# A change to a kernel

A Trainium2 kernel in Tile. Each change is traced through the code before it is run; then its result is given, and at the end why.

## The inputs

From the reference program:

~~~python
D_MODEL = 1024
BATCH = 1
SEQ = 256
DEPTH = 2
GRID_W = 64
CTX_LEN = 256
NORM_EPS = 1e-6
N_MOD = 6
D_RNN = 1024
LRU_HEADS = 16
LRU_BW = D_RNN // LRU_HEADS
LRU_C = 8.0
CONV_W = 4
CONV_LEFT = 2
RET_HEADS = 8
RET_DK = 64
RET_DV = 128
RET_CHUNK = 128
ATT_HEADS = 16
ATT_KV_HEADS = 4
ATT_HD = 64
ATT_WIN = 128
ATT_BLOCK = 128
ROPE_BASE = 10000.0
N_GROUPS = 4
EXPERTS_PER_GROUP = 8
N_EXPERTS = N_GROUPS * EXPERTS_PER_GROUP
TOP_K = 2
D_EXPERT = 512
MOE_BLOCK = 128
N_BRANCHES = 3
IN_SPLITS = (D_RNN, D_RNN, RET_HEADS * RET_DK, RET_HEADS * RET_DK, RET_HEADS * RET_DV,
             RET_HEADS * RET_DV, ATT_HEADS * ATT_HD, ATT_KV_HEADS * ATT_HD, ATT_KV_HEADS * ATT_HD,
             N_BRANCHES * D_MODEL)
D_IN = sum(IN_SPLITS)
CTX_STATE_PARTS = (0, 3, 4, 7, 8)
kernel_name = 'hybrid_lru_retention_swa_hmoe_dit'
~~~

The reference program's inputs, by name, type and shape:

~~~text
x: float32 [1, 256, 1024]
c: float32 [1, 1024]
ctx: float32 [1, 256, 1024]
c_ctx: float32 [1024]
w_mod: float32 [2, 1024, 6144]
b_mod: float32 [2, 6144]
norm1_g: float32 [2, 1024]
norm2_g: float32 [2, 1024]
w_in: float32 [2, 1024, 9728]
lru_conv_w: float32 [2, 4, 1024]
lru_conv_b: float32 [2, 1024]
lru_wa: float32 [2, 2, 16, 64, 64]
lru_ba: float32 [2, 2, 1024]
lru_wx: float32 [2, 2, 16, 64, 64]
lru_bx: float32 [2, 2, 1024]
lru_lambda: float32 [2, 2, 1024]
ret_lambda: float32 [2, 2, 8]
attn_sink: float32 [2, 16]
w_branch_a: float32 [2, 1024, 1024]
w_branch_b: float32 [2, 1024, 1024]
w_branch_c: float32 [2, 1024, 1024]
w_out: float32 [2, 1024, 1024]
router_group_w: float32 [2, 1024, 4]
router_group_b: float32 [2, 4]
router_expert_w: float32 [2, 1024, 32]
router_expert_b: float32 [2, 32]
expert_w_gate: float32 [2, 32, 1024, 512]
expert_w_up: float32 [2, 32, 1024, 512]
expert_w_down: float32 [2, 32, 512, 1024]
final_norm_g: float32 [1024]
~~~

## The kernel

This version passes the check below. Parts that the changes do not touch are left out, as marked.

~~~python
import collections
import math
from contextlib import ExitStack
import numpy as np
import concourse.bass as bass
import concourse.tile as tile
from concourse import mybir
from concourse._compat import with_exitstack
F32 = mybir.dt.float32
F32R = mybir.dt.float32r
I32 = mybir.dt.int32
AF = mybir.ActivationFunctionType
ALU = mybir.AluOpType
AX = mybir.AxisListType
P = 128
D = 1024
KT = D // P
SEG = 256
DEPTH = 2
EPS = 1e-6
D_IN = 9728
C_AX, C_AY, C_BQ, C_BK, C_BV, C_BG, C_CQ, C_CK, C_CV, C_GATE = (
    0, 1024, 2048, 2560, 3072, 4096, 5120, 6144, 6400, 6656)
NE = 32
DE = 512
CAP = 64
NEG = -1e30
RET_ORDER = [[[], [], [], [], ["k0", "q0", "v0", "g0", "v1", "g1", "k1", "q1", "v2", "g2", "v3", "g3"]],
             [["k0"], ["v0"], ["v1"], ["k1"], ["q0", "g0", "g1", "q1", "v2", "g2", "v3", "g3"]]]
RET_ORDER = [[[(s[0], int(s[1])) for s in part] for part in parts] for parts in RET_ORDER]
def _const_table():
    f32 = np.float32
    cols, at = [], {}
    def put(name, a):
        a = np.asarray(a, f32).reshape(P, -1)
        at[name] = (sum(c.shape[1] for c in cols), a.shape[1])
        cols.append(a)
    def inv(dim):
        return (f32(10000.0) ** (-(np.arange(0, dim, 2, dtype=f32) / f32(dim)))).astype(f32)
# ... lines 40 to 43 left out
    base = np.where((dd < 32)[:, None], row[None, :], col[None, :]).astype(f32)
    def rot(half):
        r = np.zeros((P, P), f32)
        for m in range(P):
            if m % (2 * half) < half:
                r[m + half, m] = -1.0
            else:
                r[m - half, m] = 1.0
        return r
    for x, ang, half in (("r", pos[None, :] * inv(64)[dd % 32][:, None], 32),
                         ("a", base * inv(32)[dd % 16][:, None], 16)):
# ... lines 55 to 70 left out
def body(ctx: ExitStack, tc: tile.TileContext, A, cst, at, out):
    nc = tc.nc
    sb = ctx.enter_context(tc.tile_pool(name="sb", bufs=1))
    psp = ctx.enter_context(tc.tile_pool(name="psp", bufs=8, space=bass.MemoryType.PSUM))
    BUFS = {"uT": 4, "yhl": 4, "y32": 2, "mg": 2, "raw": 2, "ws": 6, "dc": 1, "t4": 7, "t2": 11, "da": 1}
    SIZE = {"uT": 2048, "yhl": 2048, "y32": 2048, "mg": 2048, "raw": 2048, "ws": 1024, "dc": 2048, "t4": 1024,
            "t2": 512, "da": 640}
    cnt = [0]
    def T(tag, shape, dt=F32, name=None):
        cnt[0] += 1
        n = int(np.prod(shape[1:]))
        if tag in BUFS:
            assert n <= SIZE[tag], (tag, shape)
            return sb.tile(list(shape), dt, tag=tag, bufs=BUFS[tag], name=f"{name or tag}_{cnt[0]}",
                           padded_shape=[P, *shape[1:]] if shape[0] != P else None)
        return sb.tile(list(shape), dt, tag=tag, name=f"{name or tag}_{cnt[0]}")
    def S(shape, dt=F32, name="sm", bufs=2):
        cnt[0] += 1
        return sb.tile(list(shape), dt, tag=name, bufs=bufs, name=f"{name}_{cnt[0]}")
    def PS(shape, name="ps"):
        cnt[0] += 1
        return psp.tile(list(shape), F32, tag="ps", bufs=8, name=f"{name}_{cnt[0]}")
    act, dve, pool, pe = nc.scalar, nc.vector, nc.gpsimd, nc.tensor
    NCOL, NDR, NDA = cst.shape[1], at["cosa"][0], at["id"][0]
    cs = sb.tile([P, NCOL - NDA], F32, tag="cst", name="cst")
    nc.sync.dma_start(cs, cst[:, NDA:])
    dcs = {}
    def load_tables():
        dcs["r"] = T("dc", [P, NDR], name="dcr")
        nc.sync.dma_start(dcs["r"], cst[:, :NDR])
        dcs["a"] = T("da", [P, at["am"][0] - NDR], name="dca")
        nc.sync.dma_start(dcs["a"], cst[:, NDR:at["am"][0]])
    def load_mask():
        am = T("t2", [P, 2, P], name="am")
        nc.sync.dma_start(am, cst[:, at["am"][0]:NDA].rearrange("p (t n) -> p t n", t=2))
        dve.tensor_copy(amr, am)
    def C(name):
        o, n = at[name]
        if o >= NDA:
            return cs[:, o - NDA:o - NDA + n]
        return dcs["r"][:, o:o + n] if o < NDR else dcs["a"][:, o - NDR:o - NDR + n]
    amr = sb.tile([P, 2, P], F32R, tag="amr", name="amr")
    ident = C("id")
    identr = sb.tile([P, P], F32R, tag="identr", name="identr")
    dve.tensor_copy(identr, ident)
    ones = sb.tile([P, P], F32, tag="ones", name="ones")
    dve.memset(ones, 1.0)
    mhalf = sb.tile([P, 16], F32, tag="mhalf", name="mhalf")
    dve.memset(mhalf, -0.5)
    def rsqrt(dst, src, scale, n):
        pool.tensor_scalar(dst, src, scale, EPS, op0=ALU.mult, op1=ALU.add)
        pool.tensor_tensor(dst, dst, mhalf[:, :n].rearrange("p (a b) -> p a b", b=dst.shape[2])
                           if len(dst.shape) == 3 else mhalf[:, :n], op=ALU.pow)
    hd = tc.dram_tile([SEG, D], F32, name="h_dram")
    def src_rows(L, t):
        if L == 0:
            return A["ctx"][0, t * P:(t + 1) * P] if t < 2 else A["x"][0, (t - 2) * P:(t - 1) * P]
        return hd[(t - 2) * P:(t - 1) * P]
    class Dense:
        def __init__(self, seq):
            self.seq, self.at, self.raws, self.parts = seq, 0, {}, {}
        def load(self, upto):
            for i in range(len(self.raws), min(upto + 1, len(self.seq))):
                w2d, c0 = self.seq[i]
                self.raws[i] = T("raw", [P, 8, 256])
                nc.sync.dma_start(self.raws[i], w2d[:, c0:c0 + 256].rearrange("(k p) n -> p k n", p=P))
        def split(self, upto):
            for i in range(len(self.parts), min(upto + 1, len(self.seq))):
                self.load(i)
                raw, his, los = self.raws[i], [], []
                for kh in range(2):
                    hi = T("ws", [P, 4, 256], F32R, name="whi")
                    lo = T("ws", [P, 4, 256], F32R, name="wlo")
                    act.copy(hi, raw[:, 4 * kh:4 * kh + 4])
                    dve.tensor_sub(lo, raw[:, 4 * kh:4 * kh + 4], hi.bitcast(F32))
                    his.append(hi)
                    los.append(lo)
                self.parts[i] = his, los
        def ahead(self):
            self.load(self.at + 1)
            self.split(self.at)
        def step(self):
            i = self.at
            self.at += 1
            self.split(i)
            self.load(i + 2)
            self.split(i + 1)
            return self.parts[i]
        def T(self, x, n0, n1):
            xhi, xlo = x
            his, los = self.step()
            ps = [PS([P, n1 - n0], "pT") for _ in range(2)]
            for kh in range(2):
                for j in range(2):
                    for k in range(4):
                        kk = 4 * kh + k
                        wh, wl = his[kh][:, k, j * P:(j + 1) * P], los[kh][:, k, j * P:(j + 1) * P]
                        pe.matmul(ps[j], wh, xhi(kk)[:, n0:n1], start=kk == 0, stop=False)
                        pe.matmul(ps[j], wh, xlo(kk)[:, n0:n1], start=False, stop=False)
                        pe.matmul(ps[j], wl, xhi(kk)[:, n0:n1], start=False, stop=kk == 7)
                    tick()
            return ps
# ... lines 173 to 215 left out
    def dense_list(L):
# ... lines 217 to 222 left out
        def br(x, nm):
            return [s for dc in range(4) for s in ((w, C_GATE + D * x + 256 * dc), (A[nm][L], 256 * dc))]
        def cq(g):
            return [(w, C_CQ + 256 * g)]
# ... lines 227 to 229 left out
        return seq + [(A["w_out"][L], 256 * n) for n in range(4)]
    dns = [Dense(dense_list(L)) for L in range(DEPTH)]
    sT = sb.tile([P, 8, 32], F32, tag="sT", name="sT")
    dve.memset(sT, 0.0)
    craw = S([P, 2, 8], name="craw", bufs=1)
    nc.sync.dma_start(craw[:, 0], A["c"].rearrange("b (p k) -> p (b k)", k=8))
# ... lines 236 to 238 left out
    dve.scalar_tensor_tensor(cth, cth, 1.0, craw, op0=ALU.add, op1=ALU.mult)
    dve.tensor_scalar(sT[:, :, 0:2].rearrange("p k m -> p m k"), cth, 0.5, None, op0=ALU.mult)
    hs = {}
    for t in range(4):
        hs[t] = T("t4", [P, D], name="h0")
        nc.sync.dma_start(hs[t], src_rows(0, t))
    def load_mod0(i, half, kq, tag):
        w = T(tag, [P, 4, 512], name="wmod")
        nc.sync.dma_start(w, A["w_mod"][0, :, i * D + 512 * half:i * D + 512 * half + 512]
                          .rearrange("(p k) n -> p k n", k=8)[:, 4 * kq:4 * kq + 4])
        return w
    def load_mod(L, i, kq, tag):
        w = T(tag, [P, 2, D], name="wmod")
        nc.sync.dma_start(w, A["w_mod"][L, :, i * D:(i + 1) * D]
                          .rearrange("(p k) n -> p k n", k=8)[:, 2 * kq:2 * kq + 2])
        return w
    def load_bias(L, i):
        bt = T("t2", [P, SEG], name="bmod")
        pool.memset(bt, 0.0)
        for m in range(2):
            src = A["b_mod"][L, i * D:(i + 1) * D]
            if L == 0 and i < 2:
                nc.sync.dma_start(bt[m::32, :].rearrange("g (h n) -> g h n", h=2),
                                  src.rearrange("(h g n) -> g h n", h=2, g=4))
            else:
                nc.sync.dma_start(bt[m::32, :], src.rearrange("(g n) -> g n", g=4))
        return bt
    wmod, bmod = {}, {}
    rows, lam_all = [T("t2", [96, P], name="rows") for _ in range(DEPTH)], T("t2", [P, 64], name="lam")
    sinkb = sb.tile([P, 32], F32, tag="sinkb", name="sinkb")
    def load_small(n):
        if n == 2:
            for dst, nm in ((lam_all[:, 32:64], "ret_lambda"), (sinkb, "attn_sink")):
                nc.sync.dma_start(dst, bass.AP(tensor=A[nm].tensor, offset=A[nm].offset, ap=[[0, P], [1, 32]]))
            return
        L = 0 if n < 2 else 1
        for o, nr, nm in (((0, 8, "norm1_g"), (8, 32, "lru_conv_w"), (40, 8, "lru_conv_b")) if n == 0 else
                          ((48, 16, "lru_ba"), (64, 16, "lru_bx"), (80, 16, "lru_lambda")) if n == 1 else
                          ((0, 8, "norm1_g"), (8, 32, "lru_conv_w"), (40, 8, "lru_conv_b"), (48, 16, "lru_ba"),
                           (64, 16, "lru_bx"), (80, 16, "lru_lambda"))):
            src = A[nm][L] if len(A[nm].shape) == 2 else A[nm][L].rearrange("j d -> (j d)")
            nc.sync.dma_start(rows[L][o:o + nr, :], src.rearrange("(r c) -> r c", c=P))
    for n, tag in enumerate(["yhl"] * 4 + ["y32"] * 2 + ["mg"] * 2):
        half, i, kq = n // 4, 1 - n // 2 % 2, n % 2
        wmod[i, half, kq] = load_mod0(i, half, kq, tag)
        if n in (0, 2):
            bmod[1 - n // 2] = load_bias(0, 1 - n // 2)
        if n < 4:
            load_small(n)
        if n in (3, 5):
            dns[0].load(n // 2 - 1)
    vec = []
    for L in range(DEPTH):
        ps = PS([P, 96])
        pe.transpose(ps, rows[L], ident[:96, :96])
        vt = sb.tile([P, 96], F32, tag=f"vec{L}", name=f"vec{L}")
        dve.tensor_copy(vt, ps)
        dve.tensor_scalar(vt[:, 48:80], vt[:, 48:80], 0.5, None, op0=ALU.mult)
        dve.tensor_copy(lam_all[:, 16 * L:16 * L + 16], vt[:, 80:96])
        vec.append(vt)
    sp = sb.tile([P, 64], F32, tag="sp", name="sp")
    if True:
        mx, ab, kf, r, e, w = (T("t2", [P, 64], name=f"spx{i}") for i in range(6))
        ki = T("t2", [P, 64], I32, name="spi")
        MAGIC = 12582912.0
        dve.tensor_scalar(mx, lam_all, -1.0, 0.0, op0=ALU.mult, op1=ALU.max)
        dve.scalar_tensor_tensor(ab, lam_all, -1.0, lam_all, op0=ALU.mult, op1=ALU.max)
        dve.tensor_scalar(ab, ab, 87.0, None, op0=ALU.min)
        dve.tensor_scalar(kf, ab, 1.0 / math.log(2.0), MAGIC, op0=ALU.mult, op1=ALU.add)
        dve.tensor_scalar(kf, kf, -MAGIC, None, op0=ALU.add)
        hi = 0.693145751953125
        dve.scalar_tensor_tensor(r, kf, -hi, ab, op0=ALU.mult, op1=ALU.add)
        dve.scalar_tensor_tensor(r, kf, -(math.log(2.0) - hi), r, op0=ALU.mult, op1=ALU.add)
        act.activation(e, r, AF.Exp, scale=-0.25)
        dve.tensor_mul(e, e, e)
        dve.tensor_mul(e, e, e)
        dve.tensor_scalar(ki, kf, -8388608.0, 127 * 8388608.0, op0=ALU.mult, op1=ALU.add)
        dve.tensor_mul(e, e, ki.bitcast(F32))
        dve.tensor_scalar(r, e, 2.0, None, op0=ALU.add)
        dve.reciprocal(r, r)
        dve.tensor_mul(e, e, r)
        dve.tensor_mul(r, e, e)
        dve.tensor_scalar(w, r, 1.0 / 17, None, op0=ALU.mult)
        for n in (15, 13, 11, 9, 7, 5, 3):
            dve.scalar_tensor_tensor(w, w, 1.0 / n, r, op0=ALU.add, op1=ALU.mult)
        dve.scalar_tensor_tensor(w, w, 1.0, e, op0=ALU.add, op1=ALU.mult)
        dve.scalar_tensor_tensor(sp, w, 2.0, mx, op0=ALU.mult, op1=ALU.add)
    spm = sb.tile([P, 2, 32], F32, tag="spm", name="spm")
    dve.tensor_scalar(spm[:, 0], sp[:, :32], -2.0, None, op0=ALU.mult)
    dve.tensor_scalar(spm[:, 1], sp[:, :32], -4.0, None, op0=ALU.mult)
    nsp = sb.tile([P, 32], F32, tag="nsp", name="nsp")
    dve.tensor_scalar(nsp, sp[:, 32:64], -1.0, None, op0=ALU.mult)
    mod_d = [[tc.dram_tile([2, D], F32, name=f"modd{L}_{i}") for i in range(6)] for L in range(DEPTH)]
    modT = [[None] * 6 for _ in range(DEPTH)]
    def mod_vec(L, i):
        ps = PS([P, SEG], "psmod")
        bt = None
        for kq in range(4):
            w = load_mod(L, i, kq, "mg")
            for k in range(2):
                for g in range(4):
                    pe.matmul(ps[32 * g:32 * g + 32], sT[:, 2 * kq + k], w[:, k, g * SEG:(g + 1) * SEG],
                              start=(kq == 0 and k == 0), stop=(kq == 3 and k == 1), tile_position=(0, 32 * g))
            if kq == 2:
                bt = load_bias(L, i)
            yield
        mr = T("t2", [P, SEG], name="modrow")
        dve.tensor_add(mr, ps, bt)
        yield
        if i < 2:
            pt = PS([P, 2, P], "pst")
            for c in range(2):
                pe.transpose(pt[:, c], mr[:, c * P:(c + 1) * P], ident)
            mt = S([P, 2, 4, 2], name=f"modT{i}", bufs=2)
            dve.tensor_copy(mt.rearrange("p m g c -> p c g m"),
                            pt.rearrange("p c (g x) -> p c g x", g=4)[:, :, :, 0:2])
            modT[L][i] = mt.rearrange("p m g c -> p m (g c)")
        else:
            for m in range(2):
                nc.sync.dma_start(mod_d[L][i][m].rearrange("(g n) -> g n", g=4), mr[m::32, :])
        yield
    def mod_half(i, half):
        ps = PS([P, P], "psmod")
        for kq in range(2):
            w = wmod.pop((i, half, kq))
            for k in range(4):
                for g in range(4):
                    pe.matmul(ps[32 * g:32 * g + 32], sT[:, 4 * kq + k], w[:, k, g * P:(g + 1) * P],
                              start=kq + k == 0, stop=kq == 1 and k == 3, tile_position=(0, 32 * g))
        mr = T("t2", [P, P], name="modrow")
        dve.tensor_add(mr, ps, bmod[i][:, half * P:(half + 1) * P])
        pt = PS([P, P], "pst")
        pe.transpose(pt, mr, ident)
        if half == 0:
            modT[0][i] = S([P, 2, 8], name=f"modT{i}", bufs=2)
        dve.tensor_copy(modT[0][i][:, :, 4 * half:4 * half + 4].rearrange("p m g -> p g m"),
                        pt.rearrange("p (g x) -> p g x", g=4)[:, :, 0:2])
    def bcast(dst, dram_row):
        nc.sync.dma_start(dst, bass.AP(tensor=dram_row.tensor, offset=dram_row.offset, ap=[[0, P], [1, D]]))
    soon, pend, fills, ticks, rate = collections.deque(), collections.deque(), [iter(())], [0], [1.0]
    def tick():
        ticks[0] += 1
        while soon:
            soon.popleft()()
        for _ in range(int(ticks[0] * rate[0]) - int((ticks[0] - 1) * rate[0])):
            if pend:
                pend.popleft()()
        if ticks[0] % 4:
            next(fills[0], None)
    def drain():
        while soon:
            soon.popleft()()
        while pend:
            pend.popleft()()
    def staged(units, step):
        rows = collections.defaultdict(list)
        for u, stages in enumerate(units):
            for off, order, fn in stages:
                rows[u * step + off].append((order, u, fn))
        return [[f for _, _, f in sorted(rows[n], key=lambda r: r[:2])] for n in range(min(rows), max(rows) + 1)]
    def push(rows):
        for fs in rows:
            pend.append(lambda fs=fs: [f() for f in fs])
    def split(dst_hi, dst_lo, src):
        act.copy(dst_hi, src)
        dve.tensor_sub(dst_lo, src, dst_hi.bitcast(F32))
    def rope_T(ps, scale, n0, kind, name, then=None, dst=None):
        x = T("t2", [P, 512], name=name) if dst is None else dst
        act.activation(x[:, n0:], ps, AF.Copy, scale=scale)
        def rest():
            pr = PS([P, SEG], "prot")
            pe.matmul(pr, C("rot" + kind), x[:, SEG:], start=True, stop=True)
            tmp = T("t2", [P, SEG], name="rtmp")
            dve.tensor_mul(tmp, pr, C("sin" + kind))
            dve.tensor_mul(x[:, SEG:], x[:, SEG:], C("cos" + kind))
            dve.tensor_add(x[:, SEG:], x[:, SEG:], tmp)
            if then:
                then(x)
        soon.append(rest)
        return x
    def rms_scale(x, junk):
        ss = S([P, 1], name="ss", bufs=4)
        act.activation(junk, x, AF.Square, accum_out=ss)
        rs = S([P, 1], name="rs", bufs=4)
        rsqrt(rs, ss, 1.0 / D, 1)
        return rs
    def norm1(L, hs):
        vt = vec[L]
        xs = {}
        xt = [T("uT", [P, 2, D], name="xn") for _ in range(2)]
        rs = {}
        for t in range(5):
            if t < 4:
                xs[t] = xt[t // 2][:, t % 2]
                rs[t] = rms_scale(hs[t], xs[t])
            if t:
                if (t - 1 < 2) if L else t % 2:
                    act.activation(xs[t - 1], hs[t - 1], AF.Copy, scale=rs[t - 1])
                else:
                    dve.tensor_scalar(xs[t - 1], hs[t - 1], rs[t - 1], None, op0=ALU.mult)
        hi, lo = [], []
        for _ in range(2):
            hi.append(T("uT", [P, 4, 512], F32R, name="uhi"))
            lo.append(T("uT", [P, 4, 512], F32R, name="ulo"))
        us, early = {}, modT[L][0] is None
        pss = [PS([P, 4, P], "psu") for _ in range(8)]
        for t in range(4):
            for k in range(8):
                pe.transpose(pss[k][:, t], xs[t][:, k * P:(k + 1) * P], ident)
        for k in range(8):
            us[k] = pss[k]
            if early:
                us[k] = T("t2", [P, 4, P], name="u")
                (act.copy if k % 2 else dve.tensor_copy)(us[k], pss[k])
        a1 = S([P, 2, 8], name="a1")
        def modulate(half, n):
            if early:
                for i in (1, 0):
                    mod_half(i, half)
            s1, ck = modT[L][0], slice(4 * half, 4 * half + n)
            dve.scalar_tensor_tensor(a1[:, :, ck], modT[L][1][:, :, ck], 1.0, vt[:, None, ck].to_broadcast([P, 2, n]),
                                     op0=ALU.add, op1=ALU.mult)
            for k in range(4 * half, 4 * half + n):
                u = us[k] if early else T("t2", [P, 4, P], name="u")
                act.activation(u[:, 0:2], us[k][:, 0:2], AF.Identity, scale=a1[:, 1, k:k + 1], bias=s1[:, 1, k:k + 1])
                dve.tensor_scalar(u[:, 2:4], us[k][:, 2:4], a1[:, 0, k:k + 1], s1[:, 0, k:k + 1],
                                  op0=ALU.mult, op1=ALU.add)
                split(hi[k // 4][:, k % 4], lo[k // 4][:, k % 4], u.rearrange("p t n -> p (t n)"))
        modulate(0, 4 if early else 8)
        if early:
            dns[0].between = lambda: modulate(1, 4)
        return (lambda k: hi[k // 4][:, k % 4]), (lambda k: lo[k // 4][:, k % 4])
    lru_w = {}
    def load_lru_w(L, c):
        wb = lru_w[L, c] = T("t4", [P, 2, 4, P], name="lruw")
        pool.memset(wb, 0.0)
        for di in range(2):
            for ty, nm in enumerate(("lru_wa", "lru_wx")):
                for par in range(2):
                    nc.sync.dma_start(
                        wb[64 * par:64 * par + 64, :, 2 * di + ty, 64 * par:64 * par + 64],
                        A[nm][L, di, 4 * c + par:4 * c + 4:2].rearrange("k i j -> i k j"))
    def lru(L, dn, u, q0, between):
        vt = vec[L]
        y = [T("y32", [P, 4, 512], name="ya") for _ in range(2)]
        for c in range(4):
            lru_block(L, dn, u, q0, vt, y, c)
            between(c)
        return y
    def lru_block(L, dn, x, q0, vt, y, c):
        wb = lru_w.pop((L, c))
        if c < 3:
            load_lru_w(L, c + 1)
        px, py = dn.first(x) if dn.at == 0 and q0 == 0 else (dn.T(x, 0, 512), None)
        us = []
        for kk in range(2):
            k = 2 * c + kk
            u = T("t2", [P, 2, SEG], name="lu")
            pxv = px[kk].rearrange("p (s n) -> p s n", s=2)
            act.activation(u, pxv, AF.Identity, scale=vt[:, 8 + 16 + k:8 + 16 + k + 1], bias=vt[:, 40 + k:41 + k])
            for j in (0, 1, 3):
                s = j - 2
                a, b = max(0, -s), SEG - max(0, s)
                dve.scalar_tensor_tensor(u[:, :, a:b], pxv[:, :, a + s:b + s], vt[:, 8 + 8 * j + k:9 + 8 * j + k],
                                         u[:, :, a:b], op0=ALU.mult, op1=ALU.add)
            us.append(u.rearrange("p s n -> p (s n)"))
        st = {}
        def gates(kk, di):
            if not st:
                tags = ("yhl", "mg", "mg") if L and c % 2 else ("yhl",) * 3
                st.update((n, T(tag, [P, 4, 512], name="l" + n)) for n, tag in zip("TQG", tags))
            Tt, Q, G = st["T"], st["Q"], st["G"]
            k, i4, uf = 2 * c + kk, 2 * kk + di, us[kk]
            zr, zi = PS([P, 512], "zr"), PS([P, 512], "zi")
            pe.matmul(zr, wb[:, kk, 2 * di], uf, start=True, stop=True)
            pe.matmul(zi, wb[:, kk, 2 * di + 1], uf, start=True, stop=True)
            tr = T("t2", [P, 512], name="tr")
            act.activation(tr, zr, AF.Tanh, scale=0.5, bias=vt[:, 48 + 8 * di + k:49 + 8 * di + k])
            o = 16 * L + 8 * di + k
            act.activation(Tt[:, i4], tr, AF.Tanh, scale=spm[:, 0, o:o + 1], bias=spm[:, 0, o:o + 1])
            act.activation(Q[:, i4], tr, AF.Exp, scale=spm[:, 1, o:o + 1], bias=spm[:, 1, o:o + 1])
            dve.scalar_tensor_tensor(Q[:, i4], Q[:, i4], 1.0, Tt[:, i4], op0=ALU.add, op1=ALU.mult)
            ti = T("t2", [P, 512], name="ti")
            act.activation(ti, zi, AF.Tanh, scale=0.5, bias=vt[:, 64 + 8 * di + k:65 + 8 * di + k])
            dve.scalar_tensor_tensor(G[:, i4], ti, 1.0, uf, op0=ALU.add, op1=ALU.mult)
        py = py or dn.T(x, q0, 512)
# ... lines 525 to 535 left out
        def root():
            act.activation(st["T"], st["T"], AF.Sqrt, scale=-1.0)
# ... lines 538 to 561 left out
    def retention(L, dn, x, q0):
# ... lines 563 to 567 left out
        def table(h):
            of, ob = 16 * L + h, 16 * L + 8 + h
            lgf, spb = nsp[:, of:of + 1], sp[:, 32 + ob:33 + ob]
            tab = H[h]["tab"] = T("t4", [P, 2, 384], name="rtab")
            ta, tb = T("t2", [P, 256], name="rta"), T("t2", [P, 384], name="rtb")
            dve.scalar_tensor_tensor(ta, z[:, 256:512], lgf, mf, op0=ALU.mult, op1=ALU.add)
# ... lines 574 to 583 left out
        def score(h, jt):
            d, r = H[h], slice(64 * (h % 2), 64 * (h % 2) + 64)
            if jt == 0:
                d["sA"] = T("t2" if L else "t4", [P, 2, 512 - q0], name="rsA")
            ps = PS([P, 512], "prs")
            pe.matmul(ps[:, q0:], d["k"][r, jt * P:(jt + 1) * P], d["q"][r, q0:], start=True, stop=True)
            o = P - P * jt
            dve.tensor_mul(d["sA"][:, jt].rearrange("p (s n) -> p s n", n=SEG),
                           ps.rearrange("p (s n) -> p s n", s=2)[:, s0:], d["tab"][:, s0:, o:o + SEG])
        def score_lat(h):
            d, r = H[h], slice(64 * (h % 2), 64 * (h % 2) + 64)
            sB = d["sB"] = T("t2", [P, 2, SEG], name="rsB")
            ps = PS([P, 2, SEG], "prs2")
            for jt in range(2):
                pe.matmul(ps[:, jt], d["k"][r, SEG + jt * P:SEG + (jt + 1) * P], d["q"][r, SEG:], start=True, stop=True)
            for jt in range(2):
                o = P - P * jt
                dve.tensor_mul(sB[:, jt], ps[:, jt], d["tab"][:, 0, o:o + SEG])
        def value(h, ts):
            d, hh = H[h], h % 2
            if "py" not in d:
                d["py"] = PS([P, 4, P], "pry")
            for t in ts:
                ops = [(d["sA"][:, jt, (t - t0) * P:(t - t0 + 1) * P], jt) for jt in range(2)]
                if t >= 2:
                    ops += [(d["sB"][:, jt, (t - 2) * P:(t - 1) * P], 2 + jt) for jt in range(2)]
                for n, (sc, kt) in enumerate(ops):
                    pe.matmul(d["py"][:, t], sc, d["v"][:, kt, hh * P:(hh + 1) * P], start=n == 0, stop=n == len(ops) - 1)
# ... lines 612 to 625 left out
        def put(h):
            d, hh = H[h], h % 2
            if "y" not in st:
                st["y"] = [T("y32", [P, 4, 512], name="yb") for _ in range(2)]
            pt = PS([P, 4, P], "pryT")
            for t in range(t0, 4):
                pe.transpose(pt[:, t], d["sg"][:, t - t0, hh * P:(hh + 1) * P], ident)
            act.activation(st["y"][h // 4][:, h % 4, q0:], pt[:, t0:].rearrange("p t n -> p (t n)"), AF.Copy, scale=0.5)
        groups = [(0, 1), (2,), (3,)] if q0 == 0 else [(2,), (), (3,)]
        rows = staged([[(-1, 9, lambda h=h: table(h)), (0, 0, lambda h=h: score(h, 0)), (1, 0, lambda h=h: score(h, 1)),
# ... lines 636 to 638 left out
        K, Q, V = {}, {}, {}
        def keys(c):
            pk = dn.T(x, 0, 512)
            kt = T("t4", [P, 2, 512], name="rk2") if L else [T("t2", [P, 512], name="rk") for _ in range(2)]
            for i in range(2):
                K[2 * c + i] = rope_T(pk[i], 0.125, 0, "r", "rk", dst=kt[:, i] if L else kt[i])
        def queries(c):
            pq = dn.T(x, q0, 512)
            for i in range(2):
                Q[2 * c + i] = rope_T(pq[i], 1.0, q0, "r", "rq")
        def values(pr):
            V[pr] = T("t4", [P, 4, 256], name="rv")
            for b, ps in enumerate(dn.N(x, 0, 4)):
                act.copy(V[pr][:, 2 * b:2 * b + 2], ps)
        def gates(pr):
            sg = T("t2", [P, 2, 256], name="rg") if L else T("t4", [P, 4, 256], name="rg")
            for b, ps in enumerate(dn.N(x, t0, 4)):
                o = sg[:, 2 * b:2 * b + 2]
                act.activation(o, ps, AF.Tanh, scale=0.5)
                dve.scalar_tensor_tensor(o, o, 1.0, ps, op0=ALU.add, op1=ALU.mult)
            for hh in range(2):
                H[2 * pr + hh].update(k=K[pr], q=Q[pr], v=V[pr], sg=sg)
            n = 6 if pr else 7
            push(rows[:n] if pr < 3 else rows)
            del rows[:n]
        run = {"k": keys, "q": queries, "v": values, "g": gates}
        def early(c):
            for op, i in RET_ORDER[L][c]:
                run[op](i)
        def late(steps):
            for n, (op, i) in enumerate(RET_ORDER[L][4]):
                run[op](i)
                if n == (3 if L else 1):
                    push(steps)
            return st
        return early, late
    def attention(L, dn, x, q0):
        t0 = q0 // P
        pk = dn.T(x, 0, 512)
        ks, ys, Q = [], {}, [None] * 4
        def stack(kr, i):
# ... lines 680 to 682 left out
            else:
                kk = [T("t4", [P, 2, 512], F32R, name="ak2") for _ in range(2)]
            for g in range(2):
                r, o = slice(64 * g, 64 * g + 64), slice(64 - 64 * g, 128 - 64 * g)
# ... lines 687 to 691 left out
        for i in range(2):
            rope_T(pk[i], 1.0, 0, "a", "ak", lambda kr, i=i: stack(kr, i))
        v = T("t4", [P, 4, 256], name="av")
        for b, ps in enumerate(dn.N(x, 0, 4)):
            act.copy(v[:, 2 * b:2 * b + 2], ps)
        def score(d, g, hg, ts):
# ... lines 698 to 701 left out
            for i, t in enumerate(ts):
                o = ps[:, i * n:(i + 1) * n]
                qt = q[:, t * P:(t + 1) * P]
                pe.matmul(o, qt, ks[g][:, 0, :n], start=True, stop=False)
                pe.matmul(o, qt, ks[g][:, 1, :n], start=False, stop=t < 2)
                if t >= 2:
                    m = SEG + P if t == 2 else SEG
                    pe.matmul(o[:, m:m + P], identr, amr[:, t - 2], start=False, stop=True)
            mx, ng, e = (S([P, 2], name=nm, bufs=4) for nm in ("amx", "ang", "aes"))
            d["s"], d["e"] = S([P, 2], name="asum", bufs=4), e
# ... lines 712 to 719 left out
        def scale(d, ts):
            nt, pr, e = len(ts), d["p"], d["e"]
            dve.tensor_add(e[:, :nt], e[:, :nt], d["s"][:, :nt])
            dve.reciprocal(e[:, :nt], e[:, :nt])
            for i in range(nt):
                n = 512 // nt
                dve.tensor_scalar(pr[:, i * n:(i + 1) * n], pr[:, i * n:(i + 1) * n], e[:, i:i + 1], None, op0=ALU.mult)
        def flip(d, on_act):
            pt = PS([P, 4, P], "pat")
            for j in range(4):
                pe.transpose(pt[:, j], d["p"][:, j * P:(j + 1) * P], ident)
            d["pT"] = T("t2", [P, 4, P], name="apT")
            if on_act:
                act.copy(d["pT"], pt)
            else:
                dve.tensor_copy(d["pT"], pt)
        def value(G, pTs, g, hg):
            if hg == 0:
                G["py"] = PS([P, 4, P], "pay")
            nk = len(pTs[0])
            for kt in range(nk):
                for i in range(2):
                    pe.matmul(G["py"][64 * i:64 * i + 64, hg], v[:, kt, g * 64:g * 64 + 64], pTs[i][kt],
                              start=kt == 0, stop=kt == nk - 1, tile_position=(0, 64 * i))
        def put(G, g, s):
            if "y" not in ys:
# ... lines 746 to 757 left out
        def unit(d, g, hg, ts, more):
            units.append([(0, 0, lambda: score(d, g, hg, ts)), (1, 3, lambda: scale(d, ts)),
                          (2, 2, lambda n=len(units): flip(d, n % 2 == 0))] + more)
        for g in range(4):
            for s in range(q0 // SEG, 2):
                G = {}
                for hg in range(4):
                    ds = [{} for _ in range(1 if s == 0 else 2)]
                    def val(G=G, ds=ds, g=g, hg=hg, s=s):
                        value(G, [[ds[0]["pT"][:, 2 * i + kt] for kt in range(2)] for i in range(2)] if s == 0
                              else [[d["pT"][:, kt] for kt in range(4)] for d in ds], g, hg)
# ... lines 769 to 777 left out
        def parts(qr, res):
            q = T("t4", [P, 2, 512], F32R, name="aq2")
            for hh in range(2):
                r, o = slice(64 * hh, 64 * hh + 64), slice(64 - 64 * hh, 128 - 64 * hh)
                act.copy(q[r, hh, q0:], qr[r, q0:])
                dve.tensor_sub(q[o, hh, q0:], qr[r, q0:], q[r, hh, q0:].bitcast(F32))
            res.append(q)
        def query(g):
            pq = dn.T(x, q0, 512)
            Q[g] = []
            for i in range(2):
                rope_T(pq[i], 0.125, q0, "a", "aq", lambda qr: parts(qr, Q[g]))
            push(rows[per * g:per * g + per] if g < 3 else rows[per * g:])
        return ys, query
    def split_y(y, q0, tag="yhl"):
        res = {}
        def part(k):
            if not res.get(k // 4):
                res[k // 4] = [T(tag[k // 4] if isinstance(tag, tuple) else tag, [P, 4, 512], F32R, name="y" + nm)
                               for nm in ("hi", "lo")]
            hi, lo = res[k // 4]
            yy = y() if callable(y) else y
            tc.keep_in_program_order(act.copy(hi[:, k % 4, q0:], yy[k // 4][:, k % 4, q0:]))
            dve.tensor_sub(lo[:, k % 4, q0:], yy[k // 4][:, k % 4, q0:], hi[:, k % 4, q0:].bitcast(F32))
        get = (lambda k: res[k // 4][0][:, k % 4]), (lambda k: res[k // 4][1][:, k % 4])
        return get, [[lambda k=k: part(k), lambda k=k: part(k + 1)] for k in range(0, 8, 2)]
    def gate(dn, u, q0):
        ths = []
        for p in dn.T(u, q0, 512):
            th = T("t2", [P, 512 - q0], name="gth")
            act.activation(th, p, AF.Tanh, scale=0.5)
            ths.append(th)
        return ths
    def product(x, dc, dn, y, ths, q0, mg):
        pb = dn.T(y, q0, 512)
        for j in range(2):
            d = 2 * dc + j
            dst = mg[d // 4][:, d % 4, q0:]
            if x == 0:
                dve.scalar_tensor_tensor(dst, ths[j], 1.0, pb[j], op0=ALU.add, op1=ALU.mult)
            else:
                dve.scalar_tensor_tensor(ths[j], ths[j], 1.0, pb[j], op0=ALU.add, op1=ALU.mult)
                dve.tensor_add(dst, dst, ths[j])
    def out_proj(L, dn, mm, q0, ex):
# ... lines 822 to 825 left out
        a2 = T("mg", [P, 2, D], name="a2")
        g2 = T("t4", [P, D], name="g2")
        bcast(g2, A["norm2_g"][L])
        for m in range(2 if L == 0 else 1):
# ... lines 830 to 832 left out
        for t in range(t0, 4):
            hs[t] = T("t4", [P, D], name="h")
            nc.sync.dma_start(hs[t], src_rows(L, t))
        if L == 0:
            v01 = T("uT", [P, 2, D], name="v01")
            vs = {t: v01[:, t] for t in range(2)}
        vs.update((t, T("t4", [P, D], name="v")) for t in (2, 3))
        for nch in range(4):
            ps = dn.N(mm, t0, 4)
# ... lines 842 to 852 left out
    def onehot(R, qd, NTL):
        OH = T("ws", [P, NTL, 4, CAP], F32R, name="OH")
        dve.tensor_tensor(OH, C("io")[:, None, None, :].to_broadcast([P, NTL, 4, CAP]),
                          R[:, :, 4 * qd:4 * qd + 4].unsqueeze(3).to_broadcast([P, NTL, 4, CAP]), op=ALU.is_equal)
        return OH
    def norm2_router(L, hs, vs, q0, ex):
        t0 = q0 // P
        NTL = 4 - t0
# ... lines 861 to 863 left out
        da = T("da", [P, 288 + 2 * NTL * NE], name="rt")
        wr = da[:, :288].rearrange("p (k n) -> p k n", k=8)
        W, R = (da[:, 288 + i * NTL * NE:288 + (i + 1) * NTL * NE].rearrange("p (t n) -> p t n", t=NTL) for i in range(2))
        nc.sync.dma_start(wr[:, :, 0:4], A["router_group_w"][L].rearrange("(k p) n -> p k n", p=P))
        nc.sync.dma_start(wr[:, :, 4:36], A["router_expert_w"][L].rearrange("(k p) n -> p k n", p=P))
        br = S([P, 36], name="br", bufs=1)
# ... lines 870 to 875 left out
        lg = T("t2", [P, NTL, 36], name="lg")
        junk = T("t4", [P, D], name="junk")
        for t in range(t0, 4):
            rs = rms_scale(hs[t], junk)
            dve.scalar_tensor_tensor(vs[t], vs[t], rs, s2[:, 1 if t < 2 else 0], op0=ALU.mult, op1=ALU.add)
        pl = PS([P, NTL, 36], "plg")
        for tl in range(NTL):
            vT = []
            for kh in range(2):
                ps = PS([P, 4, P], "pvT")
                for k in range(4):
                    kk = 4 * kh + k
                    pe.transpose(ps[:, k], vs[t0 + tl][:, kk * P:(kk + 1) * P], ident)
                vT.append(T("t2", [P, 4, P], name="vT"))
                (dve.tensor_copy if kh and L else act.copy)(vT[kh], ps)
            for k in range(8):
                pe.matmul(pl[:, tl], vT[k // 4][:, k % 4], wr[:, k], start=k == 0, stop=k == 7)
# ... lines 893 to 895 left out
        def t3(n, name, tag=None):
            return T("t2", [P, NTL, n], name=name) if tag else S([P, NTL, n], name=name, bufs=1)
        def first_max(val, n, name):
            mx = t3(1, name + "m")
            dve.tensor_reduce(mx, val, axis=AX.X, op=ALU.max)
            eq = t3(n, name + "e")
            dve.tensor_tensor(eq, val, mx.to_broadcast([P, NTL, n]), op=ALU.is_equal)
            cand = t3(n, name + "c")
            io = C("io")[:, None, :n].to_broadcast([P, NTL, n])
            dve.scalar_tensor_tensor(cand, eq, -1000.0, io, op0=ALU.mult, op1=ALU.add)
            mn = t3(1, name + "n")
            dve.tensor_reduce(mn, cand, axis=AX.X, op=ALU.min)
            dve.tensor_tensor(eq, cand, mn.to_broadcast([P, NTL, n]), op=ALU.is_equal)
            return eq, mx
# ... lines 910 to 925 left out
        M = T("t2", [P, NTL + 1, NE], name="M")
        dve.memset(M[:, NTL], 0.0)
        dve.tensor_add(M[:, :NTL], M1, M2)
        pr = PS([P, NTL + 1, NE], "prk")
        pe.matmul(pr, C("lt"), M, start=True, stop=False)
        for s in range(NTL):
            n = NTL - s
            pe.matmul(pr[:, s + 1:], ones, M[:, s:s + 1].to_broadcast([P, n, NE]), start=False, stop=s == NTL - 1)
        dve.scalar_tensor_tensor(R, pr[:, :NTL], 1.0, M[:, :NTL], op0=ALU.add, op1=ALU.mult)
        OH = onehot(R, 0, NTL)
        RT = T("t2", [NE, NTL, P], F32R, name="RT")
        pt = PS([NE, NTL, P], "pRT")
        for tl in range(NTL):
            pe.transpose(pt[:, tl], R[:, tl], ident)
        act.copy(RT, pt)
        ct = S([P, NE], name="ct", bufs=1)
        dve.tensor_copy(ct, pr[:, NTL])
# ... lines 943 to 973 left out
        V = t3(NE, "V", 1)
# ... lines 975 to 987 left out
        def __init__(self, L, slots, extra):
            self.L, self.slots, self.extra, self.tiles = L, slots, extra, []
            self.seq = [(e0 + g, kind, kh) for e0 in range(0, NE, 2) for kind in ("gate", "up", "down")
                        for kh in range(2) for g in range(2)]
        def tag(self, i):
            n = len(self.slots)
            if i < n:
                return self.slots[i]
            return "mg" if i < n + self.extra else self.slots[(i - self.extra) % n]
        def load(self, n):
            for i in range(len(self.tiles), min(n, len(self.seq))):
                e, kind, kh = self.seq[i]
                src = A["expert_w_" + kind][self.L, e]
                rows = src.shape[0] // 2
                w = T(self.tag(i), [P, rows // P, src.shape[1]], name="we")
                nc.sync.dma_start(w, src[rows * kh:rows * kh + rows].rearrange("(k p) n -> p k n", p=P))
                self.tiles.append(w)
        def pair(self, p):
            self.load(12 * p + 12)
            t = self.tiles[12 * p:12 * p + 12]
            return {(kind, g): t[4 * i + g:4 * i + 4:2] for i, kind in enumerate(("gate", "up", "down"))
                    for g in range(2)}
    def swiglu(pg, pu, wsl, n):
        th = T("t2", [P, DE], name="mth")
        act.activation(th[:n], pg[:n], AF.Tanh, scale=0.5)
        dve.scalar_tensor_tensor(th[:n], th[:n], 1.0, pg[:n], op0=ALU.add, op1=ALU.mult)
        hh = T("t2", [P, DE], name="mh")
        dve.scalar_tensor_tensor(hh[:n], th[:n], wsl[:n], pu[:n], op0=ALU.mult, op1=ALU.mult)
        return hh
    def moe(L, r, ex, hs):
# ... lines 1018 to 1020 left out
        if L:
            m5 = [T("t4", [P, D], name="mod5") for _ in range(NTL // 2)]
            for m in range(NTL // 2):
                bcast(m5[m], mod_d[L][5][m])
        ex.load(12)
        for qd in range(NE // 4):
# ... lines 1027 to 1029 left out
            OH = r["OH"] if qd == 0 else onehot(R, qd, NTL)
# ... lines 1031 to 1046 left out
            for pi in range(2):
# ... lines 1048 to 1056 left out
                sel = S([NE, 2, CAP], F32R, name="sel", bufs=2)
                dve.tensor_copy(sel, ident[:NE, e0:e0 + 2].unsqueeze(2).to_broadcast([NE, 2, CAP]))
                pe.matmul(prb, sel.rearrange("e g s -> e (g s)"), RT.rearrange("e t n -> e (t n)"),
                          start=True, stop=True)
                OHT = T("t2", [P, NTL * P], F32R, name="OHT")
                dve.tensor_scalar(OHT, prb, C("ip"), None, op0=ALU.is_equal)
                last = e0 == NE - 2
                if e0 == NE - 4 and L == 0:
                    m5 = [T("ws", [P, D], name="mod5") for _ in range(NTL // 2)]
                    for m in range(NTL // 2):
# ... lines 1067 to 1074 left out
                for kind in ("gate", "up"):
                    ps = PS([P, DE], "p" + kind)
                    for k in range(8):
                        for g in range(2):
                            o = pi * P + 64 * g
                            pe.matmul(ps[64 * g:64 * g + 64], xT[k // 4][:, k % 4, o:o + 64],
                                      wts[kind, g][k // 4][:, k % 4], start=k == 0, stop=k == 7,
                                      tile_position=(0, 64 * g))
                    pgu[kind] = ps
                hh = swiglu(pgu["gate"], pgu["up"], wsl, P)
# ... lines 1085 to 1118 left out
    def moe_rest(L, r, acc):
        NTL, vh, vl, V12, w12 = r["NTL"], r["vh"], r["vl"], r["V12"], r["w12"]
        base = S([P, 1], name="base", bufs=1)
        dve.memset(base, 0.0)
        nblk = nc.values_load(r["ni"][0:1, 0:1], min_val=0, max_val=NTL * P * 2 // CAP)
        with tc.For_i(0, nblk, 1):
# ... lines 1125 to 1150 left out
            OHT = T("t2", [CAP, NTL, P], F32R, name="xOHT")
# ... lines 1152 to 1199 left out
    def mod_steps():
        for L, i in [(0, 2), (0, 4), (0, 3), (0, 5)] + [(1, i) for i in range(6)]:
            yield from mod_vec(L, i)
    fills[0] = mod_steps()
    for L in range(DEPTH):
# ... lines 1205 to 1212 left out
        early, late = retention(L, dn, u, q0)
# ... lines 1214 to 1217 left out
        for _ in fills[0]:
            pass
        mg = [T("mg", [P, 4, 512], name="mg") for _ in range(2)]
# ... lines 1221 to 1262 left out
_INS = ['x', 'c', 'ctx', 'c_ctx', 'w_mod', 'b_mod', 'norm1_g', 'norm2_g', 'w_in', 'lru_conv_w', 'lru_conv_b',
# ... lines 1264 to 1266 left out
def kernel(**inputs):
# ... lines 1268 to 1274 left out
    for name in _INS:
        a = _np.ascontiguousarray(inputs[name])
        arrays[f"in_{name}_dram"] = a
        aps[name] = nc.dram_tensor(f"in_{name}_dram", a.shape, _mybir.dt.from_np(a.dtype), kind="ExternalInput").ap()
    table, at = _const_table()
    arrays["in_const_dram"] = table
    cst = nc.dram_tensor("in_const_dram", table.shape, _mybir.dt.from_np(table.dtype), kind="ExternalInput").ap()
    out = nc.dram_tensor("out_0_dram", (1, SEG, D), F32, kind="ExternalOutput").ap()
# ... lines 1283 to 1287 left out
~~~

## The check

Each version is built for the chip and then run in the instruction-level simulator with its race detector on. The run must end, and the outputs must be finite and agree with the reference within bounds. A version can fail by a data race, a semaphore race, a deadlock, NaN or inf, wrong values, a read of memory that it has not written, or a refusal by the build. The simulator fills memory that was never written with NaN and refuses most reads of bytes that still belong to an earlier tile. Tile gives a tile its slot at its first write; tiles of one tag take their slots in the order in which the code first writes them, while other ready work may be reordered; a deadlock over slots is found when the kernel is built.

## Change 1, to the kernel above

~~~diff
--- before.py
+++ after.py
@@ -288,7 +288,7 @@
         if n in (3, 5):
             dns[0].load(n // 2 - 1)
     vec = []
-    for L in range(DEPTH):
+    def vectors(L):
         ps = PS([P, 96])
         pe.transpose(ps, rows[L], ident[:96, :96])
         vt = sb.tile([P, 96], F32, tag=f"vec{L}", name=f"vec{L}")
@@ -297,7 +297,9 @@
         dve.tensor_copy(lam_all[:, 16 * L:16 * L + 16], vt[:, 80:96])
         vec.append(vt)
     sp = sb.tile([P, 64], F32, tag="sp", name="sp")
-    if True:
+    spm = sb.tile([P, 2, 32], F32, tag="spm", name="spm")
+    nsp = sb.tile([P, 32], F32, tag="nsp", name="nsp")
+    def softplus():
         mx, ab, kf, r, e, w = (T("t2", [P, 64], name=f"spx{i}") for i in range(6))
         ki = T("t2", [P, 64], I32, name="spi")
         MAGIC = 12582912.0
@@ -323,11 +325,9 @@
             dve.scalar_tensor_tensor(w, w, 1.0 / n, r, op0=ALU.add, op1=ALU.mult)
         dve.scalar_tensor_tensor(w, w, 1.0, e, op0=ALU.add, op1=ALU.mult)
         dve.scalar_tensor_tensor(sp, w, 2.0, mx, op0=ALU.mult, op1=ALU.add)
-    spm = sb.tile([P, 2, 32], F32, tag="spm", name="spm")
-    dve.tensor_scalar(spm[:, 0], sp[:, :32], -2.0, None, op0=ALU.mult)
-    dve.tensor_scalar(spm[:, 1], sp[:, :32], -4.0, None, op0=ALU.mult)
-    nsp = sb.tile([P, 32], F32, tag="nsp", name="nsp")
-    dve.tensor_scalar(nsp, sp[:, 32:64], -1.0, None, op0=ALU.mult)
+        dve.tensor_scalar(spm[:, 0], sp[:, :32], -2.0, None, op0=ALU.mult)
+        dve.tensor_scalar(spm[:, 1], sp[:, :32], -4.0, None, op0=ALU.mult)
+        dve.tensor_scalar(nsp, sp[:, 32:64], -1.0, None, op0=ALU.mult)
     mod_d = [[tc.dram_tile([2, D], F32, name=f"modd{L}_{i}") for i in range(6)] for L in range(DEPTH)]
     modT = [[None] * 6 for _ in range(DEPTH)]
     def mod_vec(L, i):
@@ -357,22 +357,24 @@
             for m in range(2):
                 nc.sync.dma_start(mod_d[L][i][m].rearrange("(g n) -> g n", g=4), mr[m::32, :])
         yield
-    def mod_half(i, half):
-        ps = PS([P, P], "psmod")
-        for kq in range(2):
-            w = wmod.pop((i, half, kq))
-            for k in range(4):
-                for g in range(4):
-                    pe.matmul(ps[32 * g:32 * g + 32], sT[:, 4 * kq + k], w[:, k, g * P:(g + 1) * P],
-                              start=kq + k == 0, stop=kq == 1 and k == 3, tile_position=(0, 32 * g))
-        mr = T("t2", [P, P], name="modrow")
-        dve.tensor_add(mr, ps, bmod[i][:, half * P:(half + 1) * P])
-        pt = PS([P, P], "pst")
-        pe.transpose(pt, mr, ident)
-        if half == 0:
-            modT[0][i] = S([P, 2, 8], name=f"modT{i}", bufs=2)
-        dve.tensor_copy(modT[0][i][:, :, 4 * half:4 * half + 4].rearrange("p m g -> p g m"),
-                        pt.rearrange("p (g x) -> p g x", g=4)[:, :, 0:2])
+    def mod_half(half):
+        pss = [PS([P, P], "psmod") for _ in range(2)]
+        for i in (1, 0):
+            for kq in range(2):
+                w = wmod.pop((i, half, kq))
+                for k in range(4):
+                    for g in range(4):
+                        pe.matmul(pss[i][32 * g:32 * g + 32], sT[:, 4 * kq + k], w[:, k, g * P:(g + 1) * P],
+                                  start=kq + k == 0, stop=kq == 1 and k == 3, tile_position=(0, 32 * g))
+        for i in (1, 0):
+            mr = T("t2", [P, P], name="modrow")
+            dve.tensor_add(mr, pss[i], bmod[i][:, half * P:(half + 1) * P])
+            pt = PS([P, P], "pst")
+            pe.transpose(pt, mr, ident)
+            if half == 0:
+                modT[0][i] = S([P, 2, 8], name=f"modT{i}", bufs=2)
+            dve.tensor_copy(modT[0][i][:, :, 4 * half:4 * half + 4].rearrange("p m g -> p g m"),
+                            pt.rearrange("p (g x) -> p g x", g=4)[:, :, 0:2])
     def bcast(dst, dram_row):
         nc.sync.dma_start(dst, bass.AP(tensor=dram_row.tensor, offset=dram_row.offset, ap=[[0, P], [1, D]]))
     soon, pend, fills, ticks, rate = collections.deque(), collections.deque(), [iter(())], [0], [1.0]
@@ -423,7 +425,6 @@
         rsqrt(rs, ss, 1.0 / D, 1)
         return rs
     def norm1(L, hs):
-        vt = vec[L]
         xs = {}
         xt = [T("uT", [P, 2, D], name="xn") for _ in range(2)]
         rs = {}
@@ -448,13 +449,17 @@
         for k in range(8):
             us[k] = pss[k]
             if early:
-                us[k] = T("t2", [P, 4, P], name="u")
+                if k % 2 == 0:
+                    u2 = T("t4", [P, 2, 4, P], name="u")
+                us[k] = u2[:, k % 2]
                 (act.copy if k % 2 else dve.tensor_copy)(us[k], pss[k])
+        if early:
+            vectors(0)
+        vt = vec[L]
         a1 = S([P, 2, 8], name="a1")
         def modulate(half, n):
             if early:
-                for i in (1, 0):
-                    mod_half(i, half)
+                mod_half(half)
             s1, ck = modT[L][0], slice(4 * half, 4 * half + n)
             dve.scalar_tensor_tensor(a1[:, :, ck], modT[L][1][:, :, ck], 1.0, vt[:, None, ck].to_broadcast([P, 2, n]),
                                      op0=ALU.add, op1=ALU.mult)
@@ -467,6 +472,8 @@
         modulate(0, 4 if early else 8)
         if early:
             dns[0].between = lambda: modulate(1, 4)
+            vectors(1)
+            softplus()
         return (lambda k: hi[k // 4][:, k % 4]), (lambda k: lo[k // 4][:, k % 4])
     lru_w = {}
     def load_lru_w(L, c):
~~~

### Trace

1. The diff, hunk by hunk.
   - `for L in range(DEPTH):` becomes `def vectors(L)`. It touches `rows`, `lam_all`, `vec{L}` and one PSUM tile of tag "ps".
   - `spm` and `nsp` are created earlier. The `if True:` block becomes `def softplus()`, with seven "t2" tiles `spx0..5` and `spi`, and the three writes of `spm`/`nsp` move into it.
   - `mod_half(i, half)` becomes `mod_half(half)`: two "psmod" tiles are filled first, then two add/transpose/copy tails run.
   - `vt = vec[L]` in `norm1` moves below the transposes.
   - The early `u` tiles change from eight "t2" tiles [P,4,P] to four "t4" tiles [P,2,4,P].
   - `vectors(0)` runs after the `us` copies.
   - `modulate` calls `mod_half(half)` once.
   - `vectors(1)` and `softplus()` run after `modulate(0, 4)`.

2. Names and order of definition. `vec.append(vt)` runs for L=0 and then L=1, so `vec[0]` and `vec[1]` keep their indices. In `norm1` at L=0, `vectors(0)` precedes `vt = vec[L]`. At L=1, `early` is false because `modT[1][0]` is set by `mod_vec`, so nothing is called twice and `vec[1]` exists. `modulate` reads `vt` as a closure, assigned before its first call. `e`, `r`, `w`, `hi` and `MAGIC` become locals of `softplus`; the printed functions that use such names assign their own. Uses in left-out lines cannot be checked.

3. Who writes `spm`, `nsp` and `sp` before their readers? The printed readers are `gates` in `lru_block` and `table` in `retention`. Both sit in functions that work on `u`, which `norm1` returns, and `retention(L, dn, u, q0)` takes that value. `softplus()` is called inside `norm1` before its return, so the writes are traced before the reads and Tile orders them. `lam_all` has columns 32:64 from `load_small(2)`, 0:16 from `vectors(0)` and 16:32 from `vectors(1)`. All 64 are written before `mx` reads them.

4. Tag "t2", 11 slots. Could the moved softplus starve it?
   - Five tiles exist before `norm1`: `bmod[1]`, `rows[0]`, `bmod[0]`, `lam`, `rows[1]`.
   - `modulate(0,4)` adds two `modrow`, making seven. The early `u` tiles no longer come from here.
   - `softplus` needs seven: `mx`, `ab`, `kf`, `r` fill slots 8 to 11. `e`, `ki` and `w` need three releases.
   - `rows[0]` ends at the transpose in `vectors(0)`, `rows[1]` at that in `vectors(1)`, and the two `modrow` at the transposes in `mod_half(0)`. All four are traced before softplus and depend on nothing in it.
   - Held when softplus begins are only `lam`, `bmod[1]` and `bmod[0]`: with its seven at most 3+7=10 of 11.
   
   The second-half `modrow` tiles come after, when softplus's tiles have had their last reads. No cycle forms.

5. Tag "t4", 7 slots. Four `h0` tiles plus four `u2` tiles make eight, so does the last `u2` wait on something behind it? The last readers of `hs[t]` at L=0 in printed code are the `AF.Copy` activation or `tensor_scalar` that writes `xs[t]`. They precede the transposes that feed `pss[k]`, and each `pss[k]` needs all four `xs`. When `us[0]` can be copied, every `hs` has already been consumed.
   - Suppose `load_lru_w(0, 0)` was called before `norm1` (its call is left out): four `h0`, one `lruw`, then `u2` for k=0,1 and k=2,3 reach seven, and the third and fourth take two `h0` slots. Those are free.
   - `lru_block(0)` then calls `load_lru_w(L, 1)` before `dn.first`. The live tiles are two `lruw` and `u2` for k=4..7, held until `modulate(1, 4)`: four of seven, plus at most the first two `u2`.
   
   The later write order gives no wait on a later release, on either placement.

6. Shapes of `u2`. [P,2,4,P] has 1024 elements, within `SIZE["t4"]` = 1024. k=0 allocates and uses `u2[:, 0]`, k=1 uses `u2[:, 1]`, and k=6,7 use the fourth tile. `us[k]` is [P,4,P]; `u[:, 0:2]`, `u[:, 2:4]` and `u.rearrange("p t n -> p (t n)")` give the shapes of before, and the merged dimensions are contiguous (steps 128 and 1). DVE writes the even half and ACT the odd half from separate PSUM tiles. Disjoint bytes of one tile, tracked by Tile.

7. PSUM, 8 slots. The eight `psu` tiles fill it. `vectors(0)` asks for a ninth: its PE transpose waits for the release of one of them, for example `pss[0]`, whose only reader at this stage is the DVE copy into `us[0]`, traced before and waiting only on the transposes. PE has no earlier blocked work. The vt copy on DVE sits behind the `us` copies and ahead of nothing they need. Closed by `us[k] = u2[:, k % 2]` being followed at once by the copy.

8. `mod_half(half)` by hand. `pss` has index 0 and 1; i=1 runs first with kq=0,1, k=0..3, g=0..3: 32 matmuls into `pss[1]`, then 32 into `pss[0]`. Each is its own bank. `start` holds at kq=0, k=0 once for each g, covering quadrant g, as the Trainium skill's PSUM page states the zero region: one bank by the quadrants written. So no start clears another group's bits. `wmod` keys popped are (1,half,0..1) and (0,half,0..1), each once per half, the same eight keys that were stored. The slice k of `sT[:, 4 * kq + k]` is unchanged.

9. Could two psmod tiles at once block during `modulate(1, 4)`, called between parts of `first`? `first` is left out; it returns `px` and `py`, two tiles each, so four are visible as held. Four plus two psmod plus two pst are eight. Even short of that, pst for i=1 follows the DVE add that releases `pss[1]`. More held tiles than the four returned are not shown.

10. The tail of `mod_half`. The DVE add reads one PSUM operand and one SBUF operand; the transpose reads `mr` and `ident`; the copy writes `modT[0][i]`, columns 0:4 at half 0 and 4:8 at half 1. `a1` reads only `ck`: 0:4, then 4:8. Columns written match columns read each time.

11. Tag "uT" is not changed: xn twice, then hi/lo of chunk 0 in the free slots, and chunk 1 in xn's slots after the transposes. SBUF tags keep their sizes and counts, so the space is that of before. Arithmetic is the same in every instruction moved; only placement changed.

12. Weighing. No fault was found in printed lines. The riskiest new access is the fourth `u2` tile, which must take a slot of `h0`; it closes because the scaling of `hs[t - 1]` into `xs[t - 1]` precedes the transposes that feed it. Next is the pair of psmod tiles inside the unseen `first`, where the visible count fits eight. The forecast is a pass, with leftover risk in the left-out lines.

Verdict before the run: it passes the check (chance of passing: 87 in 100).

### Result

The version passed the check.

## Why change 1 passed

A near version deadlocked:

~~~text
DeadlockException: Deadlock detected!
Tile base_3430_18193 (needed by I-18194, InstMemset from kernel.py::1127) is waiting for a slot of tag 'base' of pool 'sb' (bufs=1); all of that tag's slots are held by base_1699_9371.
Tile sel_1469_8370 (needed by I-8371, InstTensorCopy from kernel.py::1063) is waiting for a slot of tag 'sel' of pool 'sb' (bufs=2); all of that tag's slots are held by sel_1402_8036, sel_1427_8154.
Tile u_52_245 (needed by I-246, InstTensorCopy from kernel.py::453) is waiting for a slot of tag 't2' of pool 'sb' (bufs=11); all of that tag's slots are held by bmod_11_96, bmod_14_110, lam_9_92, rows_8_91, u_45_231, u_46_233, u_47_235, u_48_237, u_49_239, u_50_241, u_51_243.
[cut]
~~~

From that version to this one:

~~~diff
--- before.py
+++ after.py
@@ -450,5 +450,7 @@
             us[k] = pss[k]
             if early:
-                us[k] = T("t2", [P, 4, P], name="u")
+                if k % 2 == 0:
+                    u2 = T("t4", [P, 2, 4, P], name="u")
+                us[k] = u2[:, k % 2]
                 (act.copy if k % 2 else dve.tensor_copy)(us[k], pss[k])
         if early:
~~~

The place most easily broken was tag "t2" with its 11 slots. This change moves `vectors` and `softplus` into `norm1`, so `rows[0]`, `rows[1]` and `lam` still hold slots beside `bmod[1]` and `bmod[0]` when the early `u` tiles are written: five slots gone, six left for eight tiles.

The near version kept `us[k] = T("t2", [P, 4, P], name="u")`. Its message lists `bmod_11_96`, `bmod_14_110`, `lam_9_92`, `rows_8_91` and seven `u` tiles, 4+7=11, with `u_52_245`, the eighth, waiting. `rows[0]` is absent, so its slot was evidently freed by the transpose in `vectors(0)`. None of the rest can go: the `u` and `bmod` tiles wait for `modulate`, whose `modrow` tiles come after `u_52_245` in "t2"; `rows[1]` waits for `vectors(1)`, whose PSUM tile follows the "pst" tiles that need `modrow`; `lam` waits for `softplus`. The message names the holders; this chain is read from the code and is likely. The `base` and `sel` lines are likely later waiters.

Here `u2 = T("t4", [P, 2, 4, P], name="u")` takes those tiles out of "t2". Five plus two `modrow` make seven of 11. In "t4" four `h0` and four `u2` exceed 7 by one, but every `hs` is consumed before the first copy.

The rule, first writes of a tag in code order within its slots, comes from the statement of Tile under "The check" and agrees with the message.

On a chip. No chip run of this version is shown, and a pass in the simulator leaves that open.

The trace in hindsight. The forecast was right. Step 4 decided it: "The early `u` tiles no longer come from here" and its count, 5+2=7, then 3+7=10 of 11, recount correctly, as do step 5's eight against 7 and step 8's 32 matmuls per tile.

Step 12 ranked the fourth `u2` above "t2", while the near version's run shows "t2" as the tag that broke.

Step 5's case of an early `load_lru_w` and step 9's eight PSUM tiles rested on left-out lines, `first` among them; the pass settles both for the build and the simulator, as it does step 2's unseen uses of `vec` and the moved names.

To carry over. When work that frees slots of a tag is moved behind new tiles of that tag, recount the holders at the first write of each tile, and check that some holder's last read does not itself need a tile later in that tag's order.
